# A change to a kernel

A Trainium2 kernel in raw Bass. Each change is traced through the code before it is run; then its result is given, and at the end why.

## The inputs

From the reference program:

~~~python
D_MODEL = 1024
BATCH = 1
SEQ = 256
DEPTH = 2
N_BRANCH = 4
ROPE_THETA = 500000.0
NORM_EPS = 1e-6
NEG_INF = -1e30
QBLOCK = 128
MAX_POS_OFFSET = 1024
A_GROUPS = 4
A_GROUP_DIM = 64
A_WIDTH = A_GROUPS * A_GROUP_DIM
A_CHUNK = 128
B_HEADS = 4
B_HEAD_DIM = 64
B_WIDTH = B_HEADS * B_HEAD_DIM
B_ROT_DIM = B_HEAD_DIM // 4
MOBA_BLOCK = 256
MOBA_TOPK = 3
MOBA_QCHUNK = 64
C_HEADS = 4
C_Q_RANK = 192
C_KV_RANK = 128
C_NOPE_DIM = 64
C_ROPE_DIM = 32
C_V_DIM = 64
C_QK_DIM = C_NOPE_DIM + C_ROPE_DIM
C_WIDTH = C_HEADS * C_V_DIM
D_WIDTH = 256
D_CONV = 31
FFN_DIM = 2816
N_EXPERTS = 8
TOP_K = 2
EXPERT_DIM = 1408
EXPERT_ROWS = 512
N_DENSE = (DEPTH + 1) // 2
N_MOE = DEPTH // 2
GATE_COLS = N_BRANCH * D_MODEL
A_COLS = 2 * A_WIDTH
B_COLS = 3 * B_WIDTH
C_COLS = C_Q_RANK + C_KV_RANK + C_ROPE_DIM
D_COLS = 2 * D_WIDTH
IN_COLS = GATE_COLS + A_COLS + B_COLS + C_COLS + D_COLS
kernel_name = 'hybrid_gated_gmlp_moba_mla_conv_moe_trunk'
~~~

The reference program's inputs, by name, type and shape:

~~~text
x: float32 [1, 256, 1024]
positions: int32 [1, 256]
attn_norm: float32 [2, 1024]
ffn_norm: float32 [2, 1024]
w_in: float32 [2, 1024, 6240]
a_ln_g: float32 [2, 256]
a_ln_b: float32 [2, 256]
a_ws: float32 [2, 4, 128, 128]
a_bs: float32 [2, 4, 128]
b_qn: float32 [2, 64]
b_kn: float32 [2, 64]
c_cq_norm: float32 [2, 192]
c_ckv_norm: float32 [2, 128]
c_w_uq: float32 [2, 192, 384]
c_w_ukv: float32 [2, 128, 512]
c_qn: float32 [2, 96]
c_kn: float32 [2, 96]
d_conv_w: float32 [2, 31, 256]
d_conv_b: float32 [2, 256]
d_ln_g: float32 [2, 256]
d_ln_b: float32 [2, 256]
w_branch: float32 [2, 4, 256, 1024]
w_out: float32 [2, 1024, 1024]
ffn_w_gate: float32 [1, 1024, 2816]
ffn_w_up: float32 [1, 1024, 2816]
ffn_w_down: float32 [1, 2816, 1024]
moe_router: float32 [1, 1024, 8]
moe_router_b: float32 [1, 8]
moe_w_gate: float32 [1, 8, 1024, 1408]
moe_w_up: float32 [1, 8, 1024, 1408]
moe_w_down: float32 [1, 8, 1408, 1024]
~~~

## The kernel

This version passes the check below. Parts that the changes do not touch are left out, as marked.

~~~python
from contextlib import ExitStack
import numpy as np
import concourse.bass as bass
from concourse import mybir
F32 = mybir.dt.float32
F32R = mybir.dt.float32r
I32 = mybir.dt.int32
U32 = mybir.dt.uint32
ALU = mybir.AluOpType
ACT = mybir.ActivationFunctionType
AX_X = mybir.AxisListType.X
P = 128
D = 1024
T = 256
MT = T // P
KD = D // P
# ... lines 17 to 20 left out
HD = 64
B_ROT = 16
CQ, CKV, CR = 192, 128, 32
C_QK = HD + CR
D_CONV = 31
FFN = 2816
NE = 8
# ... lines 28 to 40 left out
HALF = PIECE // 2
# ... lines 42 to 55 left out
MOE_BASE = 2 * MIX_PIECES + FPIECES
ESTEPS = [512, 512, 384]
# ... lines 58 to 66 stand in the diff
    if kind == "d":
        if i == FLAST:
# ... lines 69 to 81 left out
def h_count(k, m, g):
    return 4 * k + h_order(k).index((m, g)) + 1
def h_bank(k, m, g):
    if k % 2 == 0:
        return 4 + m + 2 * g
    return m if g else 4 + m
# ... lines 88 to 95 left out
    kind, st, part = ORDER[j]
# ... lines 97 to 104 left out
def build_trunk(nc, a, out):
    with ExitStack() as ctx:
        base = (nc.sbuf_base + 63) // 64 * 64
        top = [base]
        def place(name, shape, dt=F32):
            n = 4 * int(np.prod(shape[1:]))
            t = nc.alloc_sbuf_tensor_at(name, shape, dt, offset=top[0])
            top[0] += (n + 31) // 32 * 32
            return t
        x = place("x", [P, MT, D])
        h = place("h", [P, MT * D])
        hTh = place("hTh", [P, KD, T], F32R)
        hTl = place("hTl", [P, KD, T], F32R)
# ... lines 118 to 122 left out
        ym = place("ym", [P, MT, D])
        gain = place("gain", [P, D])
# ... lines 125 to 142 stand in the diff
        sinT = place("sinT", [P, MT, 16])
# ... lines 144 to 149 stand in the diff
        gsig = place("gsig", [P, 2, MT, 512])
        prj = place("prj", [P, MT, REST])
# ... lines 152 to 174 left out
        esig = sig[:, :, :].rearrange("p m n -> p (m n)")
        eact = act[:, :, :].rearrange("p m n -> p (m n)")
# ... lines 177 to 179 left out
        htokh = place("htokh", [P, MT, D], F32R)
        htokl = place("htokl", [P, MT, D], F32R)
# ... lines 182 to 186 left out
        pick = place("pick", [P, MT, 2, P], F32R)
        pickf = place("pickf", [P, MT, 2, P])
        pickT = place("pickT", [P, T], F32R)
# ... lines 190 to 196 stand in the diff
        wtop = place("wtop", [P, MT, 2])
        diff = place("diff", [P, MT, 2])
        hot = place("hot", [P, 2, MT, NE])
# ... lines 200 to 202 left out
        trank = place("trank", [P, 2, MT])
        tover = place("tover", [P, 2, MT])
        tpass = place("tpass", [P, 2, MT])
        trow = place("trow", [P, 2, MT])
        tkeep = place("tkeep", [P, 2, MT])
# ... lines 208 to 214 stand in the diff
        oidx = place("oidx", [P, NE])
        sel = place("sel", [P, 3, NE])
# ... lines 217 to 228 left out
        hm = h[:, :].rearrange("p (m d) -> p m d", m=MT)
        scr0, scr1 = h[:, 0:D], h[:, D:2 * D]
        probs = h[:, 0:HEADS * 384].rearrange("p (h k) -> p h k", h=HEADS)
        cT = pT[:, 0:2, :].rearrange("p h k -> p (h k)").rearrange("p (c t) -> p c t", t=T)
# ... lines 233 to 238 stand in the diff
        bank = [ctx.enter_context(nc.psum_tensor(f"bank{i}", [P, 512], F32)) for i in range(8)]
        def sem(name):
            return ctx.enter_context(nc.semaphore(name))
        x_in = [sem(f"x_in{m}") for m in range(MT)]
        pos_in, iota_ready = sem("pos_in"), sem("iota_ready")
# ... lines 244 to 247 left out
        pool_seq, dve_seq, act_seq = sem("pool_seq"), sem("dve_seq"), sem("act_seq")
# ... lines 249 to 251 left out
        x_new = sem("x_new")
        rms_root, rstd_ready, h_ready = sem("rms_root"), sem("rstd_ready"), sem("h_ready")
        hT_mm, hT_hi, hT_lo = sem("hT_mm"), sem("hT_hi"), sem("hT_lo")
# ... lines 255 to 278 left out
        tile_done = sem("tile_done")
# ... lines 280 to 290 stand in the diff
        e_aT_mm, e_aT_hi, e_aT_lo = sem("e_aT_mm"), sem("e_aT_hi"), sem("e_aT_lo")
        pick_ready, rows_ready, pick_mm, pickT_ev = sem("pick_ready"), sem("rows_ready"), sem("pick_mm"), sem("pickT_ev")
        gat_mm, gat_hi, gat_lo = sem("gat_mm"), sem("gat_hi"), sem("gat_lo")
        y_mm, y_hi, y_lo = sem("y_mm"), sem("y_hi"), sem("y_lo")
        sca_mm, sca_add = sem("sca_mm"), sem("sca_add")
        y_out, fill_in, rows_landed, trow_ready = sem("y_out"), sem("fill_in"), sem("rows_landed"), sem("trow_ready")
# ... lines 297 to 316 left out
        def split_hi(eng, pc, n=HALF):
            eng.wait_ge(raw_in[pc.slot], pc.landed)
            for hf in range(2):
                if pc.first >= PARTS // 2:
                    eng.wait_ge(w_used, 2 * pc.number + hf + 1 - PARTS)
                nc.scalar.copy(whi[pc.part(hf)][:, 0:n], pc.raw[:, hf * n:(hf + 1) * n]).then_inc(hi_done, 1)
        def split_lo(eng, pc, n=HALF, halves=(0, 1)):
            for hf in halves:
                eng.wait_ge(hi_done, 2 * pc.number + hf + 1)
                q = pc.part(hf)
                nc.vector.tensor_tensor(wlo[q][:, 0:n], pc.raw[:, hf * n:(hf + 1) * n],
                                        whi[q][:, 0:n].bitcast(F32), ALU.subtract).then_inc(lo_done, 1)
# ... lines 329 to 340 left out
        def after_mixer(l, j):
            return Piece(FFN_BASE + j) if l == 0 else Piece(MOE_BASE + j, 0, PASS_PIECES, experts=True)
# ... lines 343 to 417 left out
        def _(pool):
            pool.dma_start(posi[:, :], a['positions'][0].rearrange("(m p) -> p m", p=P),
                           allow_slow_non_contiguous=True).then_inc(pos_in, 16)
            def load_gain(k):
                pool.wait_ge(gain_free, 2 * k)
                src = a['attn_norm' if k % 2 == 0 else 'ffn_norm'][k // 2:k // 2 + 1, :]
                pool.dma_start(gain[:, :], src.to_broadcast([P, D])).then_inc(gain_in, 16)
# ... lines 425 to 443 left out
                    row(dcol[:, i, :], a[name][l].rearrange("(c p) -> p c", p=P), slow=True)
# ... lines 445 to 477 stand in the diff
            pool.dma_start(rbias[:, :], a['moe_router_b'][0:1, :].to_broadcast([P, NE])).then_inc(router_in, 16)
# ... lines 479 to 482 left out
            load_gain(2)
# ... lines 484 to 490 stand in the diff
            for c in range(2):
                for m in range(MT):
                    pool.indirect_dma_start(tokrow[c][m], None, yrows,
                                            bass.IndirectOffsetOnAxis(ap=trowi[:, c, m:m + 1], axis=0)
# ... lines 495 to 503 stand in the diff
                    for j in range(4):
                        last = nc.tensor.transpose(bank[h_bank(k, m, g)][:, P * j:P * (j + 1)],
                                                   hm[:, m, P * (4 * g + j):P * (4 * g + j + 1)], ident[:, :])
                    last.then_inc(hT_mm, 1)
            def prep(l):
                pe.wait_ge(param_in, 16 * N_PARAM * (l + 1))
                pe.wait_ge(hT_lo, 8 * l + 4)
# ... lines 511 to 772 left out
            def ffn():
# ... lines 774 to 825 left out
                a = FLAST % 2
# ... lines 827 to 879 stand in the diff
                for k in (2 * part, 2 * part + 1):
# ... lines 881 to 885 left out
                last.then_inc(gat_mm, 1)
# ... lines 887 to 907 left out
            def expert_pass(p, q, side, before=None, more=True):
# ... lines 909 to 917 stand in the diff
                            last = mm3(out_bank[:, 0:n], xgh[:, k, side, :], xgl[:, k, side, :], wh[:, j, :], wl[:, j, :],
                                       k == 0, k == KD - 1)
# ... lines 920 to 955 left out
                for j, (kind, st, part) in enumerate(ORDER):
# ... lines 957 to 961 left out
                    if kind == "d":
                        down_part(pc, st, part)
# ... lines 964 to 970 stand in the diff
                        pe.wait_ge(e_act, ES * p + 1)
# ... lines 972 to 989 left out
            idle_products(6)
            mixer(0)
            transposed_h(1, [(0, 1), (1, 0)])
# ... lines 993 to 1002 stand in the diff
            with pe.Fori(0, rounds) as r:
# ... lines 1004 to 1008 left out
        def _(act_e):
            own = [0]
            def link(ins):
                own[0] += 1
                ins.then_inc(act_seq, 1)
                act_e.wait_ge(act_seq, own[0])
            def square_sum(k, m):
                return nc.scalar.activation(ym[:, m, :], x[:, m, :], ACT.Square, accum_out=ssum[:, m:m + 1])
            def norm_upper(k, first, n):
                for m, g in h_order(k)[first:first + n]:
                    act_e.wait_ge(hT_mm, h_count(k, m, g))
                    nc.scalar.copy(hTh[:, 4 * g:4 * g + 4, P * m:P * (m + 1)],
                                   bank[h_bank(k, m, g)][:, :].rearrange("p (k t) -> p k t", t=P)).then_inc(hT_hi, 1)
            def token_norm(k, piece=None):
                if k == 0:
                    norm_upper(k, 0, 2)
                    split_hi(act_e, Piece(0), piece_half(0))
                    norm_upper(k, 2, 2)
                    split_hi(act_e, Piece(1), piece_half(1))
                    link(square_sum(k, 0))
                else:
# ... lines 1030 to 1041 stand in the diff
                for hd in range(HEADS):
                    seg = probs[:, hd, 0:P] if m == 0 else probs[:, hd, P:384]
                    last = nc.scalar.activation(seg, seg, ACT.Exp, bias=stat[:, 4 * m + hd:4 * m + hd + 1],
                                                accum_out=stat[:, 8 + 4 * m + hd:9 + 4 * m + hd])
# ... lines 1046 to 1052 left out
            def o_upper(l, i, b):
                n = BRANCH_ORDER[i]
                act_e.wait_ge(o_mm[n], l + 1)
                nc.scalar.copy(oTh[:, i, :, :], bank[b][:, :].rearrange("p (c t) -> p c t", t=T)).then_inc(o_hi[n], 1)
            def mixer(l):
                pcs = mixer_pieces(l)
                def chunk_ev(ci):
# ... lines 1060 to 1067 left out
                    if ci == 0:
                        for m in range(MT):
                            last = nc.scalar.activation(prj[:, m, D_G:D_G + BW], bank[m][:, BW:2 * BW], ACT.Sigmoid,
                                                        scale=rstd[:, 1, m:m + 1])
                    last.then_inc(prj_ev, 1)
                def square_latents():
                    lat = prj[:, :, C_Q:C_Q + 320]
                    act_e.wait_ge(prj_ev, n_chunk * l + 2)
                    nc.scalar.activation(scr0[:, 0:640].rearrange("p (m c) -> p m c", m=MT), lat,
                                         ACT.Square).then_inc(c_sq, 1)
# ... lines 1078 to 1092 left out
                def gate_ev(j):
# ... lines 1094 to 1096 left out
                    for m in range(MT):
                        nc.scalar.activation(gsig[:, j % 2, m, :], bank[2 + m][:, :], ACT.Sigmoid,
                                             scale=rstd[:, 1, m:m + 1]).then_inc(gate_sig, 1)
# ... lines 1100 to 1104 left out
                for s in range(MIX_PIECES):
# ... lines 1106 to 1117 left out
                    if s == 4:
                        act_e.wait_ge(cms, l + 1)
                        nc.scalar.activation(stat[:, 16:18], stat[:, 16:18], ACT.Sqrt, bias=eps[:, 0:1], scale=1.0 / CQ)
                        nc.scalar.activation(stat[:, 18:20], stat[:, 18:20], ACT.Sqrt, bias=eps[:, 0:1],
                                             scale=1.0 / CKV).then_inc(cms_root, 1)
# ... lines 1123 to 1127 left out
                    if s == 6:
                        act_e.wait_ge(ams, l + 1)
                        nc.scalar.activation(stat[:, 40:44:2], stat[:, 41:45:2], ACT.Sqrt,
                                             bias=eps[:, 0:1]).then_inc(ams_root, 1)
                        up_evict()
                    if s == 7:
                        chunk_ev(3)
                        act_e.wait_ge(qms, l + 1)
                        nc.scalar.activation(stat[:, 20:36], stat[:, 20:36], ACT.Sqrt, bias=eps[:, 0:1],
                                             scale=1.0 / C_QK).then_inc(qms_root, 1)
# ... lines 1138 to 1191 left out
            def ffn():
                def silu(i, b):
# ... lines 1194 to 1198 left out
                    for m in range(MT):
                        nc.scalar.activation(sig[:, m, 0:FWIDTHS[i]], bank[b + m][:, 0:FWIDTHS[i]], ACT.Silu,
                                             scale=rstd[:, 1, m:m + 1]).then_inc(sig_ready, 1)
# ... lines 1202 to 1216 left out
            def expert_pass(p, q, side, before=None, more=True):
                first = before is None
                def pc(j):
                    return Piece(MOE_BASE + j, p, PASS_PIECES, experts=True)
                def turned(st):
                    act_e.wait_ge(e_aT_mm, ES * p + st + 1)
                    n = ESTEPS[st]
                    nc.scalar.copy(eaTh[st % 2][:, 0:n], bank[4][:, 0:n]).then_inc(e_aT_hi, 1)
# ... lines 1225 to 1228 left out
                for j, (kind, st, part) in enumerate(ORDER):
                    if j + 2 < PASS_PIECES:
                        split_hi(act_e, pc(j + 2), expert_half(j + 2))
                    if kind == "g" and part == 0 and st == 1 and not more:
                        act_e.wait_ge(y_out, 16 * before + 16)
                        nc.scalar.copy(rowmark[:, :], eps[:, :]).then_inc(rows_landed, 1)
                    if kind == "g" and part:
                        n = ESTEPS[st]
                        act_e.wait_ge(w_used, 2 * pc(j).number + 2)
                        nc.scalar.activation(esig[:, 0:n], bank[2][:, 0:n], ACT.Silu).then_inc(e_sig, 1)
                    if kind == "g" and part == 0 and st == 1:
                        if not more:
                            act_e.wait_ge(pick_mm, 1)
                            nc.scalar.copy(pickT[:, :], bank[7][:, 0:T]).then_inc(pickT_ev, 1)
# ... lines 1243 to 1252 left out
            def rows_out(q):
                act_e.wait_ge(w_used, 2 * (MOE_BASE + PASS_PIECES) + 2 * PASS_PIECES * q)
                for c in range(2):
                    nc.scalar.copy(ystage[:, 512 * c:512 * (c + 1)], bank[c][:, :]).then_inc(y_hi, 1)
                act_e.wait_ge(y_hi, 2 * q + 2)
# ... lines 1258 to 1264 stand in the diff
                act_e.wait_ge(wslot_ready, 1)
# ... lines 1266 to 1271 left out
            token_norm(0)
            act_e.wait_ge(ang_ready, 2)
            nc.scalar.activation(sinT[:, :, :], sinT[:, :, :], ACT.Sin)
# ... lines 1275 to 1296 stand in the diff
            rounds = act_e.value_load(lasti[0:1, 1:2], min_val=NE // 2 - 1, max_val=PASSES // 2 - 1)
# ... lines 1298 to 1303 left out
        def _(dve):
            own = [0]
            def link(ins):
                own[0] += 1
                ins.then_inc(dve_seq, 1)
                dve.wait_ge(dve_seq, own[0])
            V = nc.vector
            def lower_hT(k, groups):
                for m, g in groups:
                    dve.wait_ge(hT_hi, h_count(k, m, g))
                    o = slice(P * m, P * (m + 1))
                    V.tensor_tensor(hTl[:, 4 * g:4 * g + 4, o],
                                    bank[h_bank(k, m, g)][:, :].rearrange("p (k t) -> p k t", t=P),
                                    hTh[:, 4 * g:4 * g + 4, o].bitcast(F32), ALU.subtract).then_inc(hT_lo, 1)
            def token_norm(k, last_piece=None, stage=0, piece=None):
                if k == 0:
                    dve.wait_ge(gain0_in, 16)
                    for m, c in h_order(0):
                        dve.wait_ge(x_in[m], 16)
                        cols = slice(512 * c, 512 * (c + 1))
                        V.tensor_tensor(hm[:, m, cols], x[:, m, cols], gain[:, cols], ALU.mult).then_inc(h_ready, 1)
                else:
                    dve.wait_ge(gain_in, 16 * k)
                    for m in range(MT):
                        for c in range(2):
                            if m == 0 or c == 0:
                                dve.wait_ge(tile_done, 3 * stage - 2 + 2 * m + c)
                            else:
                                dve.wait_ge(w_used, 2 * last_piece.number + 2)
                            cols = slice(512 * c, 512 * (c + 1))
                            o = x[:, m, cols]
                            V.tensor_tensor(o, o, bank[sum_bank(k, m, c)][:, :], ALU.add).then_inc(x_new, 1)
                            dve.wait_ge(x_new, 4 * (k - 1) + 2 * m + c + 1)
                            V.tensor_tensor(hm[:, m, cols], o, gain[:, cols], ALU.mult).then_inc(h_ready, 1)
                            if k < 3 and m == 1 and c == 0:
                                lower_hT(k, [(0, 0)])
                V.engine_nop().then_inc(gain_free, 2)
                if k == 0:
                    lower_hT(k, [(0, 0), (1, 0)])
                    split_lo(dve, Piece(0), piece_half(0))
# ... lines 1344 to 1350 stand in the diff
                    lower_hT(k, [(1, 1)])
                dve.wait_ge(rms_root, k + 1)
                V.reciprocal(rstd[:, 1, :], rstd[:, 0, :]).then_inc(rstd_ready, 1)
            def angles():
# ... lines 1355 to 1373 left out
                V.tensor_scalar(cosT[:, :, :].rearrange("p m i -> p (m i)"), neg, -1.0, float(np.pi / 2), ALU.mult,
                                ALU.add).then_inc(ang_ready, 1)
# ... lines 1376 to 1569 left out
            def mixer(l):
# ... lines 1571 to 1574 left out
                for s in range(MIX_PIECES):
# ... lines 1576 to 1624 left out
                    if s == 29:
                        dve.wait_ge(o_hi[3], l + 1)
                        V.tensor_tensor(oTl[:, 3, :, :], dacc[:, :, :], oTh[:, 3, :, :].bitcast(F32),
                                        ALU.subtract).then_inc(o_lo[3], 1)
# ... lines 1629 to 1633 left out
            def ffn():
# ... lines 1635 to 1644 left out
                def turned(i, b):
                    for g in range(FWIDTHS[i] // 256):
                        dve.wait_ge(aT_hi, 2 * i + g + 1)
                        o = slice(2 * g, 2 * g + 2)
                        V.tensor_tensor(aTl[i % 2][:, o, :], bank[b + g][:, :].rearrange("p (k t) -> p k t", t=T),
                                        aTh[i % 2][:, o, :].bitcast(F32), ALU.subtract).then_inc(aT_lo, 1)
                dve.wait_ge(rstd_ready, 2)
                for n in range(FPIECES - 1):
                    q = FFN_BASE + n
                    split_lo(dve, Piece(q + 2), HALF if n + 2 < FPIECES else piece_half(0))
                    for i in range(FLAST + 1):
# ... lines 1656 to 1659 left out
                        if i and q == ffn_piece("d", i - 1, 0):
# ... lines 1661 to 1698 stand in the diff
                                       in1=htokh[:, m, :].bitcast(F32), op0=ALU.mult,
                                       op1=ALU.subtract).then_inc(tok_lo, 1)
            def router_weights():
                dve.wait_ge(wtop_ready, 1)
                for m in range(MT):
# ... lines 1704 to 1710 stand in the diff
                link(V.tensor_scalar(over[:, :], cnt[:, :], float(SLOTS), None, ALU.is_gt))
                link(V.tensor_tensor(prefix[:, :, :], before_e[:, :, :],
                                     over[:, :].unsqueeze(1).to_broadcast([P, NE, NE]), ALU.mult))
# ... lines 1714 to 1725 left out
            def second_tables():
                V.tensor_tensor(eprod[:, :, :], sel[:, :, :], iotaf[:, 0:NE].unsqueeze(1).to_broadcast([P, 3, NE]),
# ... lines 1728 to 1734 stand in the diff
                link(V.tensor_reduce(tab[:, :, NE:NE + 3].rearrange("p r o -> p o r"), prod[:, :, :, :], AX_X, ALU.add))
                V.tensor_scalar(tab[:, 0:2, NE:NE + 3], tab[:, 0:2, NE:NE + 3], float(SLOTS), None, ALU.subtract)
                link(V.tensor_copy(eidi[:, :], eidf[:, :]))
                V.engine_nop().then_inc(tab_ready, 1)
            def token_rows():
                for c in range(2):
                    V.tensor_tensor(rprod[:, c, :, :], hot[:, c, :, :], tab[:, 0:2, 0:NE], ALU.mult)
                    last = V.tensor_tensor(oprod[:, c, :, :], hot[:, c, :, :],
                                           oidx[:, :].unsqueeze(1).to_broadcast([P, MT, NE]), ALU.mult)
                link(last)
            def token_row_numbers():
# ... lines 1746 to 1751 stand in the diff
                link(V.tensor_tensor(tpass[:, :, :], tpass[:, :, :], tover[:, :, :], ALU.mult))
                link(V.tensor_tensor(tpass[:, :, :], tpass[:, :, :], chosen, ALU.add))
                V.tensor_scalar(tkeep[:, :, :], tpass[:, :, :], lastf[:, 0:1], None, ALU.is_equal)
# ... lines 1755 to 1768 left out
            def expert_pass(p, q, side, before=None, more=True):
                first = before is None
                def pc(j):
                    return Piece(MOE_BASE + j, p, PASS_PIECES, experts=True)
                def turned(st):
                    dve.wait_ge(e_aT_hi, ES * p + st + 1)
                    n = ESTEPS[st]
                    V.tensor_tensor(eaTl[st % 2][:, 0:n], bank[4][:, 0:n], eaTh[st % 2][:, 0:n].bitcast(F32),
                                    ALU.subtract).then_inc(e_aT_lo, 1)
                def product(j, st):
                    n = ESTEPS[st]
                    dve.wait_ge(w_used, 2 * pc(j).number + 2)
                    dve.wait_ge(e_sig, ES * p + st + 1)
                    V.tensor_tensor(eact[:, 0:n], esig[:, 0:n], bank[3][:, 0:n], ALU.mult).then_inc(e_act, 1)
# ... lines 1783 to 1787 left out
                for j, (kind, st, part) in enumerate(ORDER):
# ... lines 1789 to 1824 left out
                    if side and more and kind == "d" and st == ES - 2:
                        gathered_lower(q + 1, 2 + part, 5 + part)
            def pick_tokens(q):
# ... lines 1828 to 1845 stand in the diff
                dve.wait_ge(y_hi, 2 * q + 1)
                V.scalar_tensor_tensor(out=yl[:, :], in0=bank[0][:, :], scalar=wslot[:, 0:1],
                                       in1=yh[:, :].bitcast(F32), op0=ALU.mult, op1=ALU.subtract).then_inc(y_lo, 1)
            def last_added(q, c, m):
                dve.wait_ge(sca_mm, 2 * c + m + 1)
                o = x[:, m, 512 * c:512 * (c + 1)]
                V.tensor_tensor(o, o, bank[(2, 5)[m] + c][:, :], ALU.add).then_inc(sca_add, 1)
# ... lines 1853 to 1859 left out
            ffn()
            token_norm(2, Piece(FFN_BASE + FPIECES - 1), 2, Piece(FFN_BASE + FPIECES + 1))
# ... lines 1862 to 1872 stand in the diff
            dve.wait_ge(rounds_ready, 1)
            rounds = dve.value_load(lasti[0:1, 1:2], min_val=NE // 2 - 1, max_val=PASSES // 2 - 1)
# ... lines 1875 to 1897 left out
~~~

## The check

Each version is built for the chip and then run in the instruction-level simulator with its race detector on. The run must end, and the outputs must be finite and agree with the reference within bounds. A version can fail by a data race, a semaphore race, a deadlock, NaN or inf, wrong values, a read of memory that it has not written, or a refusal by the build. The simulator fills memory that was never written with NaN and refuses most reads of bytes that still belong to an earlier tile.

## Change 1, to the kernel above

~~~diff
--- before.py
+++ after.py
@@ -58,9 +58,11 @@
 ES = len(ESTEPS)
 PASS_PIECES = 18
 TURN_PART = [1, 0]
+FIRST_BANK = [2, 3, 5, 0, 1, 4, 7, 6]
 SLOTS = 128
 PASSES = 12
 OFFSET = -MOE_BASE % RING
+RANK0 = -1024.0
 def ffn_piece(kind, i, part=0):
     first = FFN_BASE if i == 0 else FFN_BASE + 4 + 6 * (i - 1)
     parts = FWIDTHS[i] // 256 if kind != "d" else 0
@@ -125,18 +127,16 @@
         ident = place("ident", [P, P])
         tri384 = place("tri384", [P, 384])
         upper = place("upper", [P, P])
-        upstrict = place("upstrict", [P, P])
-        ones = place("ones", [P, P])
+        ranker = place("ranker", [P, P], F32R)
+        ones = place("ones", [P, P], F32R)
         mean_w = place("mean_w", [P, P])
         eps = place("eps", [P, 1])
         wr = place("wr", [P, KD, NE])
         rbias = place("rbias", [P, NE])
-        wrp = place("wrp", [P, KD, 2 * NE], F32R)
-        wrh, wrl = wrp[:, :, 0:NE], wrp[:, :, NE:2 * NE]
-        fold = place("fold", [P, NE])
-        tab = place("tab", [P, 6, PASSES])
+        tab = place("tab", [P, 4, PASSES])
         iotai = place("iotai", [P, P], I32)
         iotaf = place("iotaf", [P, P])
+        marks = place("marks", [P, P])
         before_e = place("before_e", [P, NE, NE])
         inv = place("inv", [P, 16])
         cosT = place("cosT", [P, MT, 16])
@@ -144,6 +144,7 @@
         posi = place("posi", [P, MT], I32)
         posf = place("posf", [P, MT])
         ssum = place("ssum", [P, MT])
+        ssum_half = place("ssum_half", [P, 2])
         rstd = place("rstd", [P, 2, MT])
         stat = place("stat", [P, 64])
         shared = top[0]
@@ -190,7 +191,7 @@
         wcol = place("wcol", [P, 2, MT])
         wslot = place("wslot", [P, 1])
         lg = place("lg", [P, MT, NE])
-        lgT = place("lgT", [P, T])
+        member = place("member", [P, MT, NE], F32R)
         top8 = place("top8", [P, MT, 8])
         idx8 = place("idx8", [P, MT, 8], U32)
         idxf = place("idxf", [P, MT, 2])
@@ -208,7 +209,7 @@
         tweight = place("tweight", [P, 2, MT])
         trowi = place("trowi", [P, 2, MT], I32)
         rowmark = place("rowmark", [P, 1])
-        prod = place("prod", [P, 3, 6, NE])
+        prod = place("prod", [P, 3, 4, NE])
         prefix = place("prefix", [P, NE, NE])
         cnt = place("cnt", [P, NE])
         over = place("over", [P, NE])
@@ -233,6 +234,7 @@
         dsd = pT[:, 3, 0:T]
         yTh = oTh[:, :, :, :].rearrange("p n k t -> p (n k) t")
         yTl = oTl[:, :, :, :].rearrange("p n k t -> p (n k) t")
+        hTf = ym[:, :, :].rearrange("p m d -> p (m d)").rearrange("p (k t) -> p k t", t=T)
         ysq = ym[:, :, :].rearrange("p m d -> p (m d)")
         cn = scr1[:, 0:MT * 320].rearrange("p (m c) -> p m c", m=MT)
         kc = scr1[:, 0:MT * HEADS * C_QK].rearrange("p (m c) -> p m c", m=MT)
@@ -280,11 +282,13 @@
         yT_mm, yT_hi, yT_lo = sem("yT_mm"), sem("yT_hi"), sem("yT_lo")
         sig_ready, act_ready = sem("sig_ready"), sem("act_ready")
         aT_mm, aT_hi, aT_lo = sem("aT_mm"), sem("aT_hi"), sem("aT_lo")
-        router_in, tok_hi, tok_lo, wr_hi, wr_lo = (sem("router_in"), sem("tok_hi"), sem("tok_lo"), sem("wr_hi"),
-                                                   sem("wr_lo"))
-        lg_mm, lgT_ev, lgT_mm, wtop_ready, member_ready, rank_mm, tab_ready = (
-            sem("lg_mm"), sem("lgT_ev"), sem("lgT_mm"), sem("wtop_ready"), sem("member_ready"), sem("rank_mm"),
+        router_in, tok_hi, tok_lo, ranker_ready = (sem("router_in"), sem("tok_hi"), sem("tok_lo"),
+                                                   sem("ranker_ready"))
+        hTf_ready = [[sem(f"hTf_ready{m}{g}") for g in range(2)] for m in range(MT)]
+        lg_mm, wtop_ready, member_ready, rank_mm, rank_read, tab_ready = (
+            sem("lg_mm"), sem("wtop_ready"), sem("member_ready"), sem("rank_mm"), sem("rank_read"),
             sem("tab_ready"))
+        one_mm, one_hi, one_lo = sem("one_mm"), sem("one_hi"), sem("one_lo")
         rounds_ready = sem("rounds_ready")
         e_sig, e_act = sem("e_sig"), sem("e_act")
         wslot_ready, diff_ready = sem("wslot_ready"), sem("diff_ready")
@@ -445,33 +449,24 @@
             nc.gpsimd.memset(ident[:, :], 0.0).then_inc(pool_seq, 1)
             nc.gpsimd.memset(tri384[:, :], 0.0).then_inc(pool_seq, 1)
             nc.gpsimd.memset(upper[:, :], 1.0).then_inc(pool_seq, 1)
-            nc.gpsimd.memset(upstrict[:, :], 1.0).then_inc(pool_seq, 1)
-            nc.gpsimd.memset(ones[:, :], 1.0)
-            nc.gpsimd.memset(fold[:, :], 0.0)
+            nc.gpsimd.memset(ones[:, :].bitcast(F32), 1.0)
             nc.gpsimd.memset(mean_w[:, :], 1.0 / BW)
             nc.gpsimd.memset(eps[:, :], EPS)
             for i in range(16):
                 nc.gpsimd.memset(inv[:, i:i + 1], float(np.float32(THETA) ** np.float32(-2.0 * i / 32)))
-            pool.wait_ge(pool_seq, 4)
+            pool.wait_ge(pool_seq, 3)
             nc.gpsimd.affine_select(out=ident[:, :], in_=ident[:, :], compare_op=ALU.not_equal, fill=1.0, base=0,
                                     pattern=[[-1, P]], channel_multiplier=1)
             for c in (0, 256):
                 nc.gpsimd.affine_select(out=tri384[:, c:c + P], in_=tri384[:, c:c + P], compare_op=ALU.is_ge,
                                         fill=NEG, base=0, pattern=[[-1, P]], channel_multiplier=1)
             nc.gpsimd.affine_select(out=upper[:, :], in_=upper[:, :], compare_op=ALU.is_ge, fill=0.0, base=0,
-                                    pattern=[[1, P]], channel_multiplier=-1)
-            nc.gpsimd.affine_select(out=upstrict[:, :], in_=upstrict[:, :], compare_op=ALU.is_gt, fill=0.0, base=0,
                                     pattern=[[1, P]], channel_multiplier=-1).then_inc(const_ready, 1)
             pool.wait_ge(raw_in[Piece(0).slot], Piece(0).landed)
             load_params(0)
             nc.gpsimd.iota(iotai[:, :], pattern=[[1, P]], base=0, channel_multiplier=0)
             nc.gpsimd.memset(before_e[:, :, :], 1.0).then_inc(pool_seq, 1)
-            pool.wait_ge(pool_seq, 5)
-            nc.gpsimd.affine_select(out=fold[:, :], in_=fold[:, :], compare_op=ALU.not_equal, fill=1.0, base=0,
-                                    pattern=[[-1, NE]], channel_multiplier=1).then_inc(pool_seq, 1)
-            pool.wait_ge(pool_seq, 6)
-            nc.gpsimd.affine_select(out=fold[:, :], in_=fold[:, :], compare_op=ALU.not_equal, fill=1.0, base=-NE,
-                                    pattern=[[-1, NE]], channel_multiplier=1)
+            pool.wait_ge(pool_seq, 4)
             nc.gpsimd.affine_select(out=before_e[:, :, :], in_=before_e[:, :, :], compare_op=ALU.is_gt, fill=0.0,
                                     base=0, pattern=[[1, NE], [-1, NE]], channel_multiplier=0).then_inc(iota_ready, 1)
             pool.dma_start(wr[:, :, :], a['moe_router'][0].rearrange("(k p) e -> p k e", p=P)).then_inc(router_in, 16)
@@ -484,7 +479,7 @@
             load_gain(3)
             for e in range(NE - 1, PASSES):
                 pool.dma_start(ypass[e].rearrange("p (k c) -> p k c", c=P),
-                               ones[:, :].unsqueeze(1).to_broadcast([P, D // P, P])).then_inc(fill_in, 16)
+                               ones[:, :].bitcast(F32).unsqueeze(1).to_broadcast([P, D // P, P])).then_inc(fill_in, 16)
             pool.wait_ge(fill_in, 16 * (PASSES - NE + 1))
             pool.wait_ge(trow_ready, 1)
             pool.wait_ge(rows_landed, 1)
@@ -495,9 +490,9 @@
                                             ).then_inc(tokrow_in[MT * c + m], 16)
         @block.tensor
         def _(pe):
-            def idle_products(n):
+            def idle_products(n, b=3):
                 for _ in range(n):
-                    nc.tensor.matmul(bank[3][:, 0:P], ident[:, :], upper[:, :], start=True, stop=True)
+                    nc.tensor.matmul(bank[b][:, 0:P], ident[:, :], upper[:, :], start=True, stop=True)
             def transposed_h(k, groups=None):
                 for m, g in groups or h_order(k):
                     pe.wait_ge(h_ready, h_count(k, m, g))
@@ -827,53 +822,53 @@
                 tile_by_tile(Piece(ffn_piece("d", FLAST)), 0, lambda m, hf: (aTh[a][:, hf, P * m:P * (m + 1)],
                                                                              aTl[a][:, hf, P * m:P * (m + 1)]), 2)
             def router():
-                idle_products(3)
-                pe.wait_ge(wr_lo, 1)
-                for k in range(KD):
-                    if k % 4 == 0:
-                        pe.wait_ge(hT_lo, 14 + k // 2)
-                    if k:
-                        nc.tensor.matmul(bank[7][0:NE, 0:T], wrp[:, k, 0:NE], hTl[:, k, :], start=False, stop=False,
-                                         skip_group_check=True)
-                    last = nc.tensor.matmul(bank[7][0:2 * NE, 0:T], wrp[:, k, :], hTh[:, k, :], start=(k == 0),
-                                            stop=(k == KD - 1), skip_group_check=True)
-                    if k == 0:
-                        nc.tensor.matmul(bank[7][0:NE, 0:T], wrp[:, k, 0:NE], hTl[:, k, :], start=False, stop=False,
-                                         skip_group_check=True)
-                last.then_inc(lg_mm, 1)
-                pe.wait_ge(lgT_ev, 1)
-                pe.wait_ge(iota_ready, 1)
-                for m in range(MT):
-                    last = nc.tensor.matmul(bank[6][:, 32 + 8 * m:40 + 8 * m], lgT[0:2 * NE, P * m:P * (m + 1)],
-                                            fold[0:2 * NE, :], start=True, stop=True)
-                last.then_inc(lgT_mm, 1)
-                idle_products(10)
+                def logits(m, g):
+                    pe.wait_ge(hTf_ready[m][g], 2 if m and g else 1)
+                    for k in range(4 * g, 4 * g + 4):
+                        last = nc.tensor.matmul(bank[2 + m][:, 0:NE], hTf[:, k, P * m:P * (m + 1)], wr[:, k, :],
+                                                start=(k == 0), stop=(k == KD - 1))
+                    if g:
+                        last.then_inc(lg_mm, 1)
+                transposed_h(3, [(0, 0), (0, 1), (1, 0)])
+                pe.wait_ge(router_in, 32)
+                logits(0, 0)
+                pe.wait_ge(h_ready, h_count(3, 1, 1))
+                for k in range(4, KD):
+                    last = nc.tensor.transpose(bank[1 if k < 6 else 7][:, P * (k % 2):P * (k % 2 + 1)],
+                                               hm[:, 1, P * k:P * (k + 1)], ident[:, :])
+                    if k % 2:
+                        last.then_inc(hT_mm, 1)
+                logits(0, 1)
+                logits(1, 0)
+                idle_products(2, 0)
+                logits(1, 1)
+                idle_products(8, 0)
+                pe.wait_ge(ranker_ready, 1)
                 pe.wait_ge(member_ready, 1)
-                mem = [tab[:, 2 + m, 0:NE] for m in range(MT)]
-                nc.tensor.matmul(bank[6][:, 0:8], upstrict[:, :], mem[0], start=True, stop=True)
-                nc.tensor.matmul(bank[6][:, 8:16], upstrict[:, :], mem[1], start=True, stop=False)
+                mem = [member[:, m, :] for m in range(MT)]
+                nc.tensor.matmul(bank[6][:, 0:8], ranker[:, :], mem[0], start=True, stop=True)
+                nc.tensor.matmul(bank[6][:, 8:16], ranker[:, :], mem[1], start=True, stop=False)
                 nc.tensor.matmul(bank[6][:, 8:16], ones[:, :], mem[0], start=False, stop=True)
                 nc.tensor.matmul(bank[6][:, 16:24], ones[:, :], mem[0], start=True, stop=False)
                 nc.tensor.matmul(bank[6][:, 16:24], ones[:, :], mem[1], start=False, stop=True).then_inc(rank_mm, 1)
-                idle_products(6)
+                idle_products(6, 0)
             def first_gather():
                 def product(k, tokens, m, start=False, stop=False):
-                    o = bank[(5, 6, 0, 1)[k // 2]][:, T * (k % 2):T * (k % 2) + T]
-                    return nc.tensor.matmul(o, tokens[:, m, P * k:P * (k + 1)], pick[:, m, :, :], start=start, stop=stop)
-                def opened(k):
-                    product(k, htokh, 0, start=True)
-                    product(k, htokl, 0)
-                    product(k, htokh, 1)
+                    return nc.tensor.matmul(bank[FIRST_BANK[k]][:, 0:T], tokens[:, m, P * k:P * (k + 1)],
+                                            pick[:, m, :, :], start=start, stop=stop)
                 pe.wait_ge(pick_ready, 1)
                 pe.wait_ge(tok_hi, 2)
+                for k in range(KD):
+                    if FIRST_BANK[k] == 6:
+                        pe.wait_ge(rank_read, 1)
+                    product(k, htokh, 0, start=True)
+                    product(k, htokh, 1)
                 pe.wait_ge(tok_lo, 1)
-                for part in range(4):
-                    opened(2 * part)
+                for k in range(KD):
+                    product(k, htokl, 0)
                 pe.wait_ge(tok_lo, 2)
-                for part in range(4):
-                    product(2 * part, htokl, 1, stop=True)
-                    opened(2 * part + 1)
-                    product(2 * part + 1, htokl, 1, stop=True).then_inc(gat_mm, 1)
+                for k in range(KD):
+                    product(k, htokl, 1, stop=True).then_inc(one_mm, 1)
             def gather(q, part, b):
                 if part == 0:
                     pe.wait_ge(pick_ready, q + 1)
@@ -909,9 +904,11 @@
                 first = before is None
                 def gate_up_part(pc, st, part, out_bank):
                     n = ESTEPS[st]
-                    if side == 0 and st == 0:
-                        pe.wait_ge(gat_lo, 4 * q + 2 * part + 2)
+                    if side == 0 and st == 0 and not first:
+                        pe.wait_ge(gat_lo, 4 * q + 2 * part - 2)
                     for hf in range(2):
+                        if st == 0 and first:
+                            pe.wait_ge(one_lo, 4 * part + 2 * hf + 2)
                         wh, wl = w_half(pe, pc, hf, 2 * n, n)
                         for j in range(2):
                             k = 4 * part + 2 * hf + j
@@ -964,7 +961,7 @@
                         if st < ES - 1 and part == TURN_PART[st]:
                             turn(st + 1)
                         if side and more and st == ES - 2:
-                            pe.wait_ge(gat_lo, 4 * q + 5 + part)
+                            pe.wait_ge(gat_lo, 4 * q + 1 + part)
                             gather(q + 1, 2 + part, 5 + part)
                         continue
                     if kind == "u" and part == 0 and st == 1:
@@ -993,10 +990,8 @@
             ffn()
             transposed_h(2, [(0, 1), (1, 0)])
             mixer(1)
-            transposed_h(3)
             router()
             first_gather()
-            idle_products(4)
             expert_pass(0, 0, 0)
             pe.wait_ge(rounds_ready, 1)
             rounds = pe.value_load(lasti[0:1, 1:2], min_val=NE // 2 - 1, max_val=PASSES // 2 - 1)
@@ -1030,12 +1025,33 @@
                     act_e.wait_ge(x_new, 4 * (k - 1) + 2)
                     square_sum(k, 0)
                     for i in range(4):
-                        if i == 3 and k < 3:
+                        if i == 3:
                             split_hi(act_e, piece, piece_half(1) if k == 2 else HALF)
                         norm_upper(k, i, 1)
                 link(square_sum(k, 1))
                 nc.scalar.activation(rstd[:, 0, :], ssum[:, :], ACT.Sqrt, bias=eps[:, 0:1],
                                      scale=1.0 / D).then_inc(rms_root, 1)
+            def last_norm():
+                def turned_copy(m, g, n):
+                    act_e.wait_ge(hT_mm, h_count(3, m, g))
+                    nc.scalar.copy(hTf[:, 4 * g:4 * g + n, P * m:P * (m + 1)],
+                                   bank[h_bank(3, m, g)][:, 0:P * n].rearrange("p (k t) -> p k t", t=P)
+                                   ).then_inc(hTf_ready[m][g], 1)
+                nc.scalar.activation(stat[:, 62:63], eps[:, :], ACT.Sqrt)
+                act_e.wait_ge(x_new, 10)
+                nc.scalar.activation(esig, x[:, 0, :], ACT.Square, accum_out=ssum[:, 0:1])
+                act_e.wait_ge(x_new, 11)
+                link(nc.scalar.activation(eact[:, 0:512], x[:, 1, 0:512], ACT.Square, accum_out=ssum_half[:, 0:1]))
+                link(nc.scalar.activation(ssum_half[:, 1:2], ssum_half[:, 0:1], ACT.Identity, bias=eps[:, 0:1],
+                                          scale=1.0 / D))
+                turned_copy(0, 0, 4)
+                act_e.wait_ge(x_new, 12)
+                link(nc.scalar.activation(eact[:, 512:D], x[:, 1, 512:D], ACT.Square, accum_out=ssum[:, 1:2]))
+                nc.scalar.activation(rstd[:, 0, 0:1], ssum[:, 0:1], ACT.Sqrt, bias=eps[:, 0:1], scale=1.0 / D)
+                nc.scalar.activation(rstd[:, 0, 1:2], ssum[:, 1:2], ACT.Sqrt, bias=ssum_half[:, 1:2],
+                                     scale=1.0 / D).then_inc(rms_root, 1)
+                turned_copy(0, 1, 4)
+                turned_copy(1, 1, 2)
             def attention_exp(l, which, m):
                 if m == 0:
                     act_e.wait_ge(mx_ready, 2 * l + which + 1)
@@ -1258,7 +1274,7 @@
                 act_e.dma_start(ypass[bass.ds(q, 1), :, :].rearrange("e p d -> (e p) d"),
                                 ystage[:, :]).then_inc(y_out, 16)
             def gathered_upper(q, part, b):
-                act_e.wait_ge(gat_mm, 4 * q + part + 1)
+                act_e.wait_ge(gat_mm, 4 * q + part - 3)
                 nc.scalar.copy(hTh[:, 2 * part:2 * part + 2, :],
                                bank[b][:, :].rearrange("p (k t) -> p k t", t=T)).then_inc(gat_hi, 1)
             def rows_upper():
@@ -1275,22 +1291,19 @@
             nc.scalar.activation(cosT[:, :, :], cosT[:, :, :], ACT.Sin).then_inc(trig_ready, 1)
             mixer(0)
             token_norm(1, after_mixer(0, 1))
-            act_e.wait_ge(router_in, 32)
-            nc.scalar.copy(wrh, wr[:, :, :]).then_inc(wr_hi, 1)
             ffn()
             token_norm(2, Piece(FFN_BASE + FPIECES + 1))
             mixer(1)
-            token_norm(3, after_mixer(1, 1))
-            act_e.wait_ge(lg_mm, 1)
-            nc.scalar.copy(lgT[0:2 * NE, :], bank[7][0:2 * NE, 0:T]).then_inc(lgT_ev, 1)
+            last_norm()
             act_e.wait_ge(rstd_ready, 4)
             for m in range(MT):
                 nc.scalar.mul(htokh[:, m, :], hm[:, m, :], rstd[:, 1, m:m + 1]).then_inc(tok_hi, 1)
             split_hi(act_e, after_mixer(1, 1))
             act_e.wait_ge(diff_ready, 1)
             nc.scalar.activation(wtop[:, :, :], diff[:, :, :], ACT.Sigmoid).then_inc(wtop_ready, 1)
-            for part in range(4):
-                gathered_upper(0, part, (5, 6, 0, 1)[part])
+            for k in range(KD):
+                act_e.wait_ge(one_mm, k + 1)
+                nc.scalar.copy(hTh[:, k, :], bank[FIRST_BANK[k]][:, 0:T]).then_inc(one_hi, 1)
             expert_pass(0, 0, 0)
             act_e.wait_ge(rounds_ready, 1)
             act_e.wait_ge(fill_in, 16 * (PASSES - NE + 1))
@@ -1344,7 +1357,11 @@
                     lower_hT(k, [(0, 1), (1, 1)])
                     split_lo(dve, Piece(1), piece_half(1))
                 elif k == 3:
-                    lower_hT(k, [(0, 0), (1, 0), (0, 1), (1, 1)])
+                    for done, b, first, n in ((15, 5, 0, 4), (17, 7, 6, 2)):
+                        dve.wait_ge(hT_mm, done)
+                        V.tensor_copy(hTf[:, first:first + n, P:2 * P],
+                                      bank[b][:, 0:P * n].rearrange("p (k t) -> p k t", t=P)
+                                      ).then_inc(hTf_ready[1][first // 4], 1)
                 else:
                     lower_hT(k, [(0, 1), (1, 0)])
                     split_lo(dve, piece, piece_half(1) if k == 2 else HALF)
@@ -1661,38 +1678,37 @@
                             turned(i, 6)
             def router_prep():
                 dve.wait_ge(iota_ready, 1)
-                V.tensor_copy(iotaf[:, :], iotai[:, :])
+                link(V.tensor_copy(iotaf[:, :], iotai[:, :]))
+                V.tensor_scalar(marks[:, :], iotaf[:, :], RANK0, None, ALU.add)
                 V.memset(tab[:, :, :], 0.0)
-                dve.wait_ge(wr_hi, 1)
-                V.tensor_tensor(wrl, wr[:, :, :], wrh.bitcast(F32), ALU.subtract).then_inc(wr_lo, 1)
+                V.scalar_tensor_tensor(out=ranker[:, :], in0=ident[:, :], scalar=RANK0 - 1.0, in1=upper[:, :],
+                                       op0=ALU.mult, op1=ALU.add).then_inc(ranker_ready, 1)
             def router():
-                dve.wait_ge(lgT_mm, 1)
                 dve.wait_ge(rstd_ready, 4)
                 for m in range(MT):
-                    last = V.scalar_tensor_tensor(out=lg[:, m, :], in0=bank[6][:, 32 + 8 * m:40 + 8 * m],
-                                                  scalar=rstd[:, 1, m:m + 1], in1=rbias[:, :], op0=ALU.mult, op1=ALU.add)
+                    dve.wait_ge(lg_mm, m + 1)
+                    link(V.scalar_tensor_tensor(out=lg[:, m, :], in0=bank[2 + m][:, 0:NE], scalar=rstd[:, 1, m:m + 1],
+                                                in1=rbias[:, :], op0=ALU.mult, op1=ALU.add))
+                    link(V.max(top8[:, m, :], lg[:, m, :]))
+                    last = V.max_index(idx8[:, m, :], top8[:, m, :], lg[:, m, :])
                 link(last)
-                for m in range(MT):
-                    last = V.max(top8[:, m, :], lg[:, m, :])
-                link(last)
+                link(V.tensor_copy(idxf[:, :, :], idx8[:, :, 0:2]))
+                chosen = idxf[:, :, :].rearrange("p m s -> p s m")
+                link(V.tensor_tensor(hot[:, :, :, :],
+                                     iotaf[:, 0:NE].unsqueeze(1).unsqueeze(1).to_broadcast([P, 2, MT, NE]),
+                                     chosen.unsqueeze(3).to_broadcast([P, 2, MT, NE]), ALU.is_equal))
+                V.tensor_tensor(member[:, :, :], hot[:, 0, :, :], hot[:, 1, :, :], ALU.add).then_inc(member_ready, 1)
                 for s in range(2):
                     last = V.tensor_tensor(diff[:, :, s:s + 1], top8[:, :, s:s + 1], top8[:, :, 1 - s:2 - s],
                                            ALU.subtract)
                 last.then_inc(diff_ready, 1)
-                for m in range(MT):
-                    last = V.max_index(idx8[:, m, :], top8[:, m, :], lg[:, m, :])
-                link(last)
-                link(V.tensor_copy(idxf[:, :, :], idx8[:, :, 0:2]))
-                for s in range(2):
-                    for m in range(MT):
-                        last = V.tensor_scalar(hot[:, s, m, :], iotaf[:, 0:NE], idxf[:, m, s:s + 1], None, ALU.is_equal)
-                link(last)
-                V.tensor_tensor(tab[:, 2:4, 0:NE], hot[:, 0, :, :], hot[:, 1, :, :], ALU.add).then_inc(member_ready, 1)
-                token_lower(0)
-                dve.wait_ge(member_ready, 1)
                 dve.wait_ge(rank_mm, 1)
+                rank = bank[6][:, 0:2 * NE].rearrange("p (m e) -> p m e", m=MT)
+                V.tensor_tensor(pick[:, :, :, :], marks[:, :].unsqueeze(1).unsqueeze(1).to_broadcast([P, MT, 2, P]),
+                                rank[:, :, 0:2].unsqueeze(3).to_broadcast([P, MT, 2, P]),
+                                ALU.is_equal).then_inc(pick_ready, 1)
                 V.tensor_copy(cnt[:, :], bank[6][:, 16:24])
-                link(V.tensor_copy(tab[:, 0:2, 0:NE], bank[6][:, 0:16].rearrange("p (m e) -> p m e", m=MT)))
+                V.tensor_copy(tab[:, 0:2, 0:NE], rank).then_inc(rank_read, 1)
             def token_lower(m):
                 dve.wait_ge(tok_hi, m + 1)
                 V.scalar_tensor_tensor(out=htokl[:, m, :], in0=hm[:, m, :], scalar=rstd[:, 1, m:m + 1],
@@ -1704,7 +1720,7 @@
                     last = V.tensor_scalar(hotw[:, m, :], hot[:, 0, m, :], wtop[:, m, 0:1], None, ALU.mult)
                 link(last)
                 for m in range(MT):
-                    last = V.scalar_tensor_tensor(out=tab[:, 4 + m, 0:NE], in0=hot[:, 1, m, :], scalar=wtop[:, m, 1:2],
+                    last = V.scalar_tensor_tensor(out=tab[:, 2 + m, 0:NE], in0=hot[:, 1, m, :], scalar=wtop[:, m, 1:2],
                                                   in1=hotw[:, m, :], op0=ALU.mult, op1=ALU.add)
                 link(last)
             def second_passes():
@@ -1728,7 +1744,7 @@
                                 ALU.mult)
                 for o in range(3):
                     last = V.tensor_tensor(prod[:, o, :, :], tab[:, :, 0:NE],
-                                           sel[:, o, :].unsqueeze(1).to_broadcast([P, 6, NE]), ALU.mult)
+                                           sel[:, o, :].unsqueeze(1).to_broadcast([P, 4, NE]), ALU.mult)
                 link(last)
                 V.memset(eidf[:, NE + 3:PASSES], 0.0)
                 V.tensor_reduce(eidf[:, NE:NE + 3], eprod[:, :, :], AX_X, ALU.add)
@@ -1746,6 +1762,7 @@
                 chosen = idxf[:, :, :].rearrange("p m c -> p c m")
                 V.tensor_reduce(trank[:, :, :], rprod[:, :, :, :], AX_X, ALU.add)
                 link(V.tensor_reduce(tpass[:, :, :], oprod[:, :, :, :], AX_X, ALU.add))
+                link(V.tensor_scalar(trank[:, :, :], trank[:, :, :], RANK0, None, ALU.subtract))
                 V.tensor_scalar(tover[:, :, :], trank[:, :, :], float(SLOTS) - 0.5, None, ALU.is_gt)
                 link(V.scalar_tensor_tensor(out=tpass[:, :, :], in0=tpass[:, :, :], scalar=float(NE), in1=chosen,
                                             op0=ALU.add, op1=ALU.subtract))
@@ -1828,18 +1845,16 @@
                 for side in range(2):
                     for m in range(MT):
                         rank = tab[:, m, bass.ds(2 * q + side, 1)]
-                        member = tab[:, 2 + m, bass.ds(2 * q + side, 1)]
-                        last = V.tensor_scalar(pick[:, m, side, :], iotaf[:, :], rank, member, ALU.is_equal, ALU.mult)
+                        last = V.tensor_scalar(pick[:, m, side, :], marks[:, :], rank, None, ALU.is_equal)
                 last.then_inc(pick_ready, 1)
             def pick_rows(q, side):
                 for m in range(MT):
                     rank = tab[:, m, bass.ds(2 * q + side, 1)]
-                    member = tab[:, 2 + m, bass.ds(2 * q + side, 1)]
-                    V.tensor_scalar(pickf[:, m, side, :], iotaf[:, :], rank, member, ALU.is_equal, ALU.mult)
-                    last = V.tensor_copy(wcol[:, side, m:m + 1], tab[:, 4 + m, bass.ds(2 * q + side, 1)])
+                    V.tensor_scalar(pickf[:, m, side, :], marks[:, :], rank, None, ALU.is_equal)
+                    last = V.tensor_copy(wcol[:, side, m:m + 1], tab[:, 2 + m, bass.ds(2 * q + side, 1)])
                 last.then_inc(rows_ready, 1)
             def gathered_lower(q, part, b):
-                dve.wait_ge(gat_hi, 4 * q + part + 1)
+                dve.wait_ge(gat_hi, 4 * q + part - 3)
                 V.tensor_tensor(hTl[:, 2 * part:2 * part + 2, :], bank[b][:, :].rearrange("p (k t) -> p k t", t=T),
                                 hTh[:, 2 * part:2 * part + 2, :].bitcast(F32), ALU.subtract).then_inc(gat_lo, 1)
             def row_lower(q):
@@ -1862,11 +1877,14 @@
             mixer(1)
             token_norm(3, mixer_pieces(1)[-1], 3, after_mixer(1, 1))
             router()
-            pick_tokens(0)
-            token_lower(1)
-            split_lo(dve, after_mixer(1, 1), halves=(0,))
-            for part in range(4):
-                gathered_lower(0, part, (5, 6, 0, 1)[part])
+            for m in range(MT):
+                token_lower(m)
+            for k in range(KD):
+                if k == 4:
+                    split_lo(dve, after_mixer(1, 1), halves=(0,))
+                dve.wait_ge(one_hi, k + 1)
+                V.tensor_tensor(hTl[:, k, :], bank[FIRST_BANK[k]][:, 0:T], hTh[:, k, :].bitcast(F32),
+                                ALU.subtract).then_inc(one_lo, 1)
             split_lo(dve, after_mixer(1, 1), halves=(1,))
             router_weights()
             expert_pass(0, 0, 0)
~~~

### Trace

1. Hunks in order.
- Constants: `FIRST_BANK`, `RANK0 = -1024.0`.
- SBUF: `upstrict`, `wrp`, `fold`, `lgT` go. `ranker`, `marks`, `ssum_half`, `member` come. `ones` becomes F32R. `tab` drops from 6 rows to 4 and `prod` follows. `hTf` is a view of `ym`.
- Semaphores: `wr_hi`, `wr_lo`, `lgT_ev`, `lgT_mm` go. `ranker_ready`, four `hTf_ready`, `rank_read`, `one_mm/hi/lo` come.
- Pool: fewer constants, so `pool_seq` waits become 3 and 4. `ones` is bitcast for the memset and the fill DMA.
- PE: `idle_products` takes a bank. New `router` (logits in banks 2 and 3, ranks in 6) and `first_gather` over eight banks. `gat_lo` waits shift by 4.
- ACT: `last_norm` replaces `token_norm(3)`. `gat_mm` wait shifts. `one_*` loop.
- DVE: hTf copies, `router_prep`, `router`, weight rows 2 and 3, `trank` offset, pick without a member factor, `gat_hi` wait shifts, `one_lo` loop.

2. Pool counts. Three memsets (`ident`, `tri384`, `upper`) carry `pool_seq`, then `wait_ge(pool_seq, 3)`. `before_e` makes 4, and the next wait is 4. The `const_ready` increment now rides on the `upper` select, the last of its group. Closed.

3. Does the new rank arithmetic hold? `upper[p,f]` is 1 for f >= p. `ranker = ident*(RANK0-1)+upper` gives -1025+1 = -1024 on the diagonal, 1 for p < f, 0 below. So row t of `ranker.T @ member` is -1024*member[t] plus the earlier members. A member of rank 5 gets -1019, and `marks[5]` = 5-1024 = -1019, a match. A non-member gets a count >= 0, while marks span -1024..-897, so no match. Second tile: `ones` times `mem[0]` adds up to 128, and rank 200 gives -824, outside marks, so it is dropped as an overflow. All are small integers, exact in an fp32 accumulator.

4. Overflow passes. `tab[:,0:2,NE:NE+3]` is the selected rank minus 128: rank 200 becomes -952 = `marks[72]`. Rank 5 becomes -1147, no match. A non-member or unselected column is >= -128, no match. Column 11 stays 0 from the memset, no match. The dropped member factor is therefore not needed. `token_row_numbers` restores ranks by `trank - RANK0`, linked after both reductions and before `tover`. Weights are written to `tab[:, 2 + m]` and read from `2 + m`; `prod` and its broadcast both use 4. Consistent.

5. Transpose counts for k=3, with `h_order(3)` not printed. `x_new` waits 10, 11, 12 and the DVE m, c loop fit (0,0),(0,1),(1,0),(1,1). Banks by `h_bank`: 4, 0, 5, 1. `transposed_h` gives `hT_mm` 13, 14, 15. The split last group gives 16 after k=5 (bank 1) and 17 after k=7 (bank 7). ACT waits 13, 14 and 16; DVE waits 15 for bank 5 and 17 for bank 7. ACT copies chunks 4 and 5, DVE chunks 6 and 7, of token tile 1. The pair semaphore `hTf_ready[1][1]` is awaited at 2, which needs both engines. Every block of `hTf` has a writer before `logits` reads it.

6. Is there a cycle among PE, ACT and DVE? DVE produces `x_new` 9..12 and `h_ready` 13..16 with no wait on `hTf`. ACT's `turned_copy(0, 0, 4)` needs x_new 11 and hT_mm 13. PE's `logits(0, 0)` needs that copy, then come the last transposes, so 16 and 17 arrive. ACT's single `rms_root` increment is the fourth and DVE waits `k + 1` = 4. DVE then waits `lg_mm` 1 and 2, raised by `logits(0, 1)` and `logits(1, 1)`. No cycle.

7. Can `logits(0, 0)` in bank 2 meet a DVE read of a sum? Before it PE has passed `h_ready` 15, so only the sum of m=1, c=1 may still be open. `sum_bank` is left out. The transposes take 4, 0, 5, 1 and 7; which bank the last sum sits in is not shown. Banks 3, 7 and 1 are written only after `h_ready` 16, and bank 6 later still. Only bank 2 stays open, with no printed line against it.

8. Other bank reuse.
- `idle_products(2, 0)` follows `logits(0, 1)`, which waited for ACT's read of bank 0.
- Bank 2 and 3 logits are read by linked DVE instructions ahead of `pick_ready`, so `first_gather` may overwrite them.
- Bank 4 closes by `hTf_ready[0][0]`, 5 by `[1][0]`, 1 and 7 by the count 2 on `[1][1]`.
- Bank 6 is read by the pick, `cnt` and `tab` copies; the last carries `rank_read` and PE waits for it at k=7.
- VectorE is strict FIFO per the Trainium skill's PSUM page, so the last reader's increment stands after the other two. Closed.

9. Interleaved accumulation. `first_gather` opens eight groups at once, each in its own bank, and `start=True` clears bits per 2 KiB bank (the Trainium skill's PSUM page). The groups stay independent. Logits in banks 2 and 3 likewise. Three rank groups share bank 6, each finished before the next start, so cleared bits do no harm.

10. Handoff to the first expert pass. ACT copies at `one_mm` k+1, DVE subtracts at `one_hi` k+1. Gate part 0, hf 0 waits `one_lo` 2, covering chunks 0 and 1 and also freeing banks 2 and 3. The middle trip, part 0 hf 1, waits 4; part 1 hf 1 waits 8. DVE's `split_lo` at k=4 needs only `hi_done`, which ACT raises before its copies. No cycle.

11. Shifted counts. Gather q=1, part 0 was awaited at 5 and is now 4+0-3 = 1. The not-first wait 4q+2part-2 gives 2 and 4 for q=1; the side wait 4q+1+part at q=0 gives 1 and 2. Four fewer increments everywhere, matching `first_gather` leaving that semaphore.

12. `last_norm` numbers and hazards. Tile 1: `sqrt(ssum/D + half/D + eps)`, the right mean square. `ssum_half` is linked twice, and `ssum` is linked before the roots. `esig` and `eact` are scratch because `ym` now holds `hTf`. They may lie in the region after `shared`, over mixer buffers. At x_new 10 the m=0 output tiles are done, so gate and projection reads are behind. Whether `oTh` (`yTh`), still read for m=1, overlaps is in left-out lines. Previous `ym` readers are behind `x_new` too.

13. Operands. The pick reads one PSUM input and one SBUF input with three free dims; GpSimd touches no PSUM. `ones` is written as F32 by bitcast and read as F32R by matmuls whose two operands are both F32R; the bytes 1.0 are exact, and the Trainium skill does not state a producer rule. `router_in` 32 is waited by PE, and DVE's `rbias` read is behind `lg_mm`. `ranker` is guarded by `ranker_ready`; its inputs `ident` and `upper` precede `iota_ready`. `marks` reads `iotaf` after a link.

14. Space. 512 (`wrp`), 1024 (`lgT`) and 32 (`fold`), plus the `tab` and `prod` cuts, leave; `marks` 512, `member` 64 and `ssum_half` 32 enter. `ranker` takes the place of `upstrict`. It shrinks.

15. Weighing. Every printed count, bank and offset closes. Residual doubt is the unseen `sum_bank`, the overlay under `esig`, and the bitcast `ones`. The riskiest new access is `first_gather` overwriting eight banks, closed by `pick_ready`, the `hTf_ready` waits and `pe.wait_ge(rank_read, 1)`. The forecast is a pass.

Verdict before the run: it passes the check (chance of passing: 75 in 100).

### Result

The version passed the check. It also gave the right result on a Trainium2 chip.

## Why change 1 passed

A near version failed with a data race:

~~~text
PsumBankConflict: PSUM bank conflict (core 0): Activation READ(bank1) and the earlier DVE READ(bank1) both use PSUM bank 1, partitions 0-31, and nothing orders them: the earlier instruction is DVE instruction #679 and engine Activation is only synchronized with DVE instructions through #676.
Prior Instruction I-9208 : DVE TensorCopy wait:S[hT_mm]>=16 out=[dt.float32@ym_70_set+1664:[[2048, 128], [256, 2], [1, 128]]] in=[dt.float32@bank1_set+256:[[512, 128], [1, 256]]]  update:S[hTf_ready11]++1
[cut]
~~~

From that version to this one:

~~~diff
--- before.py
+++ after.py
@@ -833,10 +833,15 @@
                 pe.wait_ge(router_in, 32)
                 logits(0, 0)
-                transposed_h(3, [(1, 1)])
+                pe.wait_ge(h_ready, h_count(3, 1, 1))
+                for k in range(4, KD):
+                    last = nc.tensor.transpose(bank[1 if k < 6 else 7][:, P * (k % 2):P * (k % 2 + 1)],
+                                               hm[:, 1, P * k:P * (k + 1)], ident[:, :])
+                    if k % 2:
+                        last.then_inc(hT_mm, 1)
                 logits(0, 1)
                 logits(1, 0)
-                idle_products(2, 7)
+                idle_products(2, 0)
                 logits(1, 1)
-                idle_products(8, 7)
+                idle_products(8, 0)
                 pe.wait_ge(ranker_ready, 1)
                 pe.wait_ge(member_ready, 1)
@@ -847,5 +852,5 @@
                 nc.tensor.matmul(bank[6][:, 16:24], ones[:, :], mem[0], start=True, stop=False)
                 nc.tensor.matmul(bank[6][:, 16:24], ones[:, :], mem[1], start=False, stop=True).then_inc(rank_mm, 1)
-                idle_products(6, 7)
+                idle_products(6, 0)
             def first_gather():
                 def product(k, tokens, m, start=False, stop=False):
@@ -1353,9 +1358,9 @@
                     split_lo(dve, Piece(1), piece_half(1))
                 elif k == 3:
-                    for m, g, c in ((1, 0, 0), (1, 1, 2)):
-                        dve.wait_ge(hT_mm, h_count(k, m, g))
-                        V.tensor_copy(hTf[:, 4 * g + c:4 * g + 4, P * m:P * (m + 1)],
-                                      bank[h_bank(k, m, g)][:, P * c:512].rearrange("p (k t) -> p k t", t=P)
-                                      ).then_inc(hTf_ready[m][g], 1)
+                    for done, b, first, n in ((15, 5, 0, 4), (17, 7, 6, 2)):
+                        dve.wait_ge(hT_mm, done)
+                        V.tensor_copy(hTf[:, first:first + n, P:2 * P],
+                                      bank[b][:, 0:P * n].rearrange("p (k t) -> p k t", t=P)
+                                      ).then_inc(hTf_ready[1][first // 4], 1)
                 else:
                     lower_hT(k, [(0, 1), (1, 0)])
~~~

The weakest place is the last transposed block, tile 1 with chunks 4 to 7. Activation and DVE share its copying, and no semaphore orders one copy against the other. What keeps it right is `bank[1 if k < 6 else 7][:, P * (k % 2):P * (k % 2 + 1)]`. Chunks 4 and 5 land in bank 1, read by Activation's `turned_copy(1, 1, 2)`. Chunks 6 and 7 land in bank 7, read by DVE after `hT_mm` 17.

The near version put all four chunks in bank 1 through `transposed_h(3, [(1, 1)])`. Its DVE copy, I-9208, waited only for `hT_mm` 16 and read bank 1 from column 256. The message sets that read against an Activation read of bank 1, likely `turned_copy(1, 1, 2)`, and says that nothing orders them. Both reads start from the same PE increment, and their columns differ.

The deciding rule is in the message, and the Trainium skill's PSUM page agrees: two engines on one bank and quadrant collide, reads against reads included, even at disjoint columns. The near version on a chip is not run.

With bank 7 now holding data, the filler `idle_products(2, 7)` also had to leave it, and became `idle_products(2, 0)`. Bank 0 is free there, because `logits(0, 1)` has waited for Activation's copy of it.

The trace in hindsight. The forecast was right. Step 5 decided it in part: it recounted `hT_mm` 16 and 17 and gave bank 1 to ACT and bank 7 to DVE. It tested that each block has a writer and that PE waits for both engines. Step 8 tested reuse by PE, and no step asked whether two readers of one bank collide, which is the real risk.

Step 7 is false at "Only bank 2 stays open": the transposes at `h_ready` 13, 14 and 15 write banks 4, 0 and 5 before 16 as well, so four banks rest on `sum_bank`.

Steps 5, 7 and 12 lean on left-out lines (`h_order`, `sum_bank`, the overlay of `esig`). The passing run settles those doubts for this version, and the bitcast `ones` of step 13 too.

To carry over. When a change divides the evacuation of one PSUM block between ScalarE and VectorE, check that each engine's part is in its own bank, or in its own quadrants of the bank, or that a semaphore orders the two reads, since disjoint columns do not help; then check that filler matmuls have left the newly used bank.
